# Allocation of the eight PSUM banks between the two tags, and the pacing of the last scan steps beside the output projection

A Trainium2 kernel in Tile, reviewed for correctness before it was run.

## The reference

~~~python
import jax, jax.numpy as jnp
from jax import lax
import numpy as np
D_MODEL = 1024
BATCH = 1
SEQ = 1024
DEPTH = 1
D_MIX = D_MODEL
D_CONV = D_MIX // 2
CONV_GROUPS = 8
CONV_GROUP_DIM = D_CONV // CONV_GROUPS
CONV_WIDTH = 3
GDN_HEADS = 4
GDN_HEAD_DIM = (D_MIX - D_CONV) // GDN_HEADS
GDN_WIDTH = GDN_HEADS * GDN_HEAD_DIM
GDN_CONV_WIDTH = 4
GDN_CHUNK = 64
D_FF = 2816
NORM_EPS = 1e-6
D_IN_PROJ = 3 * D_CONV + 4 * GDN_WIDTH + 2 * GDN_HEADS
kernel_name = 'hybrid_conv_gdn_macaron'
def rmsnorm(x, w, eps=NORM_EPS):
    xf = x.astype(jnp.float32)
    y = xf * lax.rsqrt(jnp.mean(xf * xf, axis=-1, keepdims=True) + eps)
    return (y * w.astype(jnp.float32)).astype(x.dtype)
def l2norm(x, eps=NORM_EPS):
    return x * lax.rsqrt(jnp.sum(x * x, axis=-1, keepdims=True) + eps)
def swiglu_ffn(x, w_in, w_out):
    gate, up = jnp.split(x @ w_in, 2, axis=-1)
    return (jax.nn.silu(gate) * up) @ w_out
def causal_depthwise_conv(x, w):
    K, C = w.shape
    return lax.conv_general_dilated(
        x, w[:, None, :].astype(x.dtype), window_strides=(1,), padding=[(K - 1, 0)],
        dimension_numbers=('NWC', 'WIO', 'NWC'), feature_group_count=C)
def short_conv_mixer(b_gate, c_gate, h, conv_w, out_gain):
    y = b_gate * causal_depthwise_conv(c_gate * h, conv_w)
    bsz, t, _ = y.shape
    y = rmsnorm(y.reshape(bsz, t, CONV_GROUPS, CONV_GROUP_DIM),
                out_gain.reshape(CONV_GROUPS, CONV_GROUP_DIM))
    return y.reshape(bsz, t, D_CONV)
def gated_delta_rule_chunked(q, k, v, g, beta):
    bsz, t, nh, dk = q.shape
    dv = v.shape[-1]
    c = GDN_CHUNK
    n = t // c
    q = q * (dk ** -0.5)
    to_chunks = lambda a: a.reshape(bsz, n, c, nh, a.shape[-1]).transpose(0, 3, 1, 2, 4)
    q, k, v = to_chunks(q), to_chunks(k), to_chunks(v)
    beta = beta.reshape(bsz, n, c, nh).transpose(0, 3, 1, 2)
    g = jnp.cumsum(g.reshape(bsz, n, c, nh).transpose(0, 3, 1, 2), axis=-1)
    k_beta = k * beta[..., None]
    v_beta = v * beta[..., None]
    causal = jnp.tril(jnp.ones((c, c), dtype=bool))
    strict = jnp.tril(jnp.ones((c, c), dtype=bool), -1)
    gdiff = g[..., :, None] - g[..., None, :]
    decay = jnp.exp(jnp.where(causal, gdiff, -jnp.inf))
    lower = jnp.where(strict, jnp.einsum('bhncd,bhnsd->bhncs', k_beta, k) * decay, 0.0)
    rhs = jnp.concatenate([v_beta, k_beta * jnp.exp(g)[..., None]], axis=-1)
    sol = lax.linalg.triangular_solve(lower, rhs, left_side=True, lower=True, unit_diagonal=True)
    u, w = sol[..., :dv], sol[..., dv:]
    attn_intra = jnp.where(causal, jnp.einsum('bhncd,bhnsd->bhncs', q, k) * decay, 0.0)
    q_dec = q * jnp.exp(g)[..., None]
    k_dec = k * jnp.exp(g[..., -1:] - g)[..., None]
    g_last = jnp.exp(g[..., -1])
    xs = tuple(jnp.moveaxis(a, 2, 0) for a in (q_dec, k_dec, u, w, attn_intra, g_last))
    def step(state, inp):
        q_c, k_c, u_c, w_c, a_c, gl = inp
        v_new = u_c - jnp.einsum('bhck,bhkv->bhcv', w_c, state)
        o_c = jnp.einsum('bhck,bhkv->bhcv', q_c, state) + jnp.einsum('bhcs,bhsv->bhcv', a_c, v_new)
        state = state * gl[..., None, None] + jnp.einsum('bhck,bhcv->bhkv', k_c, v_new)
        return state, o_c
    s0 = jnp.zeros((bsz, nh, dk, dv), jnp.float32)
    _, o = lax.scan(step, s0, xs)
    return o.transpose(1, 0, 3, 2, 4).reshape(bsz, t, nh, dv)
def gated_deltanet_mixer(q, k, v, z, b, a, conv_w, A_log, dt_bias, norm_w):
    bsz, t, _ = q.shape
    qkv = jax.nn.silu(causal_depthwise_conv(jnp.concatenate([q, k, v], axis=-1), conv_w))
    q, k, v = jnp.split(qkv.astype(jnp.float32), 3, axis=-1)
    heads = lambda a_: a_.reshape(bsz, t, GDN_HEADS, GDN_HEAD_DIM)
    q, k, v = l2norm(heads(q)), l2norm(heads(k)), heads(v)
    beta = jax.nn.sigmoid(b.astype(jnp.float32))
    g = -jnp.exp(A_log.astype(jnp.float32)) * jax.nn.softplus(a.astype(jnp.float32) + dt_bias.astype(jnp.float32))
    o = gated_delta_rule_chunked(q, k, v, g, beta)
    o = rmsnorm(o, norm_w) * jax.nn.silu(heads(z).astype(jnp.float32))
    return o.reshape(bsz, t, GDN_WIDTH).astype(z.dtype)
def setup_inputs(seed: int = 0) -> dict:
    key = jax.random.key(seed)
    ks = jax.random.split(key, 20)
    nrm = lambda k_, shape, fan_in: jax.random.normal(k_, shape, jnp.float32) * (fan_in ** -0.5)
    gain = lambda k_, shape: 1.0 + 0.05 * jax.random.normal(k_, shape, jnp.float32)
    L = DEPTH
    return {
        'x': jax.random.normal(ks[0], (BATCH, SEQ, D_MODEL), jnp.float32),
        'ffn1_norm': gain(ks[1], (L, D_MODEL)),
        'ffn1_w_in': nrm(ks[2], (L, D_MODEL, 2 * D_FF), D_MODEL),
        'ffn1_w_out': nrm(ks[3], (L, D_FF, D_MODEL), D_FF),
        'mix_norm': gain(ks[4], (L, D_MODEL)),
        'w_mix_in': nrm(ks[5], (L, D_MODEL, D_IN_PROJ), D_MODEL),
        'conv_short_w': nrm(ks[6], (L, CONV_WIDTH, D_CONV), CONV_WIDTH),
        'conv_out_norm': gain(ks[7], (L, D_CONV)),
        'gdn_conv_w': nrm(ks[8], (L, GDN_CONV_WIDTH, 3 * GDN_WIDTH), GDN_CONV_WIDTH),
        'gdn_A_log': jnp.log(jax.random.uniform(ks[9], (L, GDN_HEADS), jnp.float32, 1.0, 16.0)),
        'gdn_dt_bias': 1.0 + 0.1 * jax.random.normal(ks[10], (L, GDN_HEADS), jnp.float32),
        'gdn_out_norm': gain(ks[11], (L, GDN_HEAD_DIM)),
        'w_mix_out': nrm(ks[12], (L, D_MIX, D_MODEL), D_MIX),
        'ffn2_norm': gain(ks[13], (L, D_MODEL)),
        'ffn2_w_in': nrm(ks[14], (L, D_MODEL, 2 * D_FF), D_MODEL),
        'ffn2_w_out': nrm(ks[15], (L, D_FF, D_MODEL), D_FF),
        'final_norm': gain(ks[16], (D_MODEL,)),
    }
def reference(x, ffn1_norm, ffn1_w_in, ffn1_w_out, mix_norm, w_mix_in, conv_short_w, conv_out_norm,
              gdn_conv_w, gdn_A_log, gdn_dt_bias, gdn_out_norm, w_mix_out, ffn2_norm, ffn2_w_in,
              ffn2_w_out, final_norm):
    sizes = [D_CONV, D_CONV, D_CONV, GDN_WIDTH, GDN_WIDTH, GDN_WIDTH, GDN_WIDTH, GDN_HEADS, GDN_HEADS]
    splits = np.cumsum(sizes)[:-1].tolist()
    h = x
    for layer in range(DEPTH):
        h = h + 0.5 * swiglu_ffn(rmsnorm(h, ffn1_norm[layer]), ffn1_w_in[layer], ffn1_w_out[layer])
        u = rmsnorm(h, mix_norm[layer]) @ w_mix_in[layer]
        cb, cc, ch, gq, gk, gv, gz, gb, ga = jnp.split(u, splits, axis=-1)
        y_conv = short_conv_mixer(cb, cc, ch, conv_short_w[layer], conv_out_norm[layer])
        y_gdn = gated_deltanet_mixer(gq, gk, gv, gz, gb, ga, gdn_conv_w[layer], gdn_A_log[layer],
                                     gdn_dt_bias[layer], gdn_out_norm[layer])
        h = h + jnp.concatenate([y_conv, y_gdn], axis=-1) @ w_mix_out[layer]
        h = h + 0.5 * swiglu_ffn(rmsnorm(h, ffn2_norm[layer]), ffn2_w_in[layer], ffn2_w_out[layer])
    return rmsnorm(h, final_norm)
_drawn_inputs = setup_inputs
def setup_inputs(seed=0):
    import zlib
    import numpy as np
    out = dict(_drawn_inputs(seed))
    spreads = {}
    factors = {'gdn_A_log': 3.363, 'gdn_dt_bias': 8.0, 'gdn_out_norm': 3.82, 'ffn2_norm': 3.404}
    for name, (base, spread) in spreads.items():
        noise = np.random.default_rng([zlib.crc32(name.encode()), seed]).standard_normal(out[name].shape)
        drawn = base * np.exp(spread * noise) if base else spread * noise
        out[name] = __import__('jax').numpy.asarray(drawn.astype(out[name].dtype))
    for name, factor in factors.items():
        out[name] = (out[name] * factor).astype(out[name].dtype)
    return out
~~~

## The kernel before

This version deadlocked:

~~~text
DeadlockException: Deadlock detected!
Tile whi_5056 (needed by I-5058, InstTensorCopy from kernel.py::88) is waiting for a slot of tag 'whi' (without tag= or offset=, a tile's tag is its name) of pool 'wp' (bufs=7); all of that tag's slots are held by whi_4874, whi_4902, whi_4930, whi_4958, whi_4978, whi_5010, whi_5032.
Tile ps_ps_4985 (needed by I-4995, InstMatmult from kernel.py::160) is waiting for a slot of tag 'mm' of pool 'pp' (bufs=3); all of that tag's slots are held by ps_ps_4043, ps_ps_4045, ps_ps_4983.
Tile raw_5072 (needed by I-5073, InstDMACopy from kernel.py::83) is waiting for a slot of tag 'raw' (without tag= or offset=, a tile's tag is its name) of pool 'wp' (bufs=8); all of that tag's slots are held by raw_4920, raw_4946, raw_4948, raw_4966, raw_4968, raw_4998, raw_5000, raw_5048.
If the tiles on a line above must be live at the same time, raise bufs= for their tag or give some of them another tag.
  line 1351, in kernel: with _tile.TileContext(nc) as tc:
~~~

Parts that the change does not touch are left out, as marked.

~~~python
from contextlib import ExitStack
import concourse.bass as bass
import concourse.tile as tile
from concourse import mybir
from concourse._compat import with_exitstack
F32 = mybir.dt.float32
F32R = mybir.dt.float32r
AF = mybir.ActivationFunctionType
ALU = mybir.AluOpType
P = 128
D = 1024
T = 1024
KT = D // P
KH = KT // 2
HALF = 512
NH = T // HALF
FF = 2816
NJ = FF // P
NK = NJ // 2
HEADS = 4
C = 128
NCH = T // C
CPH = NCH // NH
EPS = 1e-6
SLOTS = 56
RAWS = 8
WBUFS = 7
TEMPS = 21
AHEAD_PREP, AHEAD_LOAD = 4, 9
BLK = 32
NB = C // BLK
PACE = (2.7, 2.05)
EARLY = 5
INSIDE = 2
SUM_STEP = 4
C_ID, C_LE, C_GT, C_ONE = 0, 128, 256, 384
C_IND = 512
C_PN = C_IND + 2
C_PP = C_PN + 8
NCONST = C_PP + 8
V_N = {"ffn1": 0, "mix": 8, "ffn2": 16, "final": 24}
V_CS = 32
V_CO = V_CS + 12
V_GC = V_CO + 4
V_AL = V_GC + 48
V_DT = V_AL + 4
V_GN = V_DT + 4
NVEC = V_GN + 1
@with_exitstack
def tile_hybrid(
    ctx: ExitStack,
    tc: tile.TileContext,
    xT: bass.AP,
    xtok: bass.AP,
    w1_in: bass.AP,
    w1_out: bass.AP,
    w_qkv: bass.AP,
    w_ba: bass.AP,
    w_z: bass.AP,
    w_cv: bass.AP,
    w_mo: bass.AP,
    w2_in: bass.AP,
    w2_out: bass.AP,
    cst: bass.AP,
    eye: bass.AP,
    vec: bass.AP,
    out: bass.AP,
):
    nc = tc.nc
    PS = bass.MemoryType.PSUM
    const = ctx.enter_context(tc.tile_pool(name="const", bufs=1))
    dram = ctx.enter_context(tc.tile_pool(name="dram", bufs=1, space=bass.MemoryType.DRAM))
    wp = ctx.enter_context(tc.tile_pool(name="wp", bufs=1))
    xp = ctx.enter_context(tc.tile_pool(name="xp", bufs=1))
    def slot(dt, name):
        return xp.tile([P, HALF], dt, name=name, tag="s", bufs=SLOTS)
    def raw_tile(name="raw"):
        return wp.tile([P, HALF], F32, name=name, tag="raw", bufs=RAWS)
    def tt_tile(name):
        return wp.tile([P, HALF], F32, name=name, tag="tt", bufs=4)
    def load(src):
        raw = raw_tile()
        tc.keep_in_program_order(nc.sync.dma_start(out=raw, in_=src))
        return raw
    def split(src, alloc, names=("hi", "lo")):
        hi = alloc(F32R, names[0])
        lo = alloc(F32R, names[1])
        tc.keep_in_program_order(nc.scalar.copy(out=hi, in_=src))
        nc.vector.tensor_tensor(out=lo, in0=src, in1=hi.bitcast(F32), op=ALU.subtract)
        return hi, lo
    def wsplit(src):
        return split(src, lambda dt, name: wp.tile([P, HALF], dt, name=name, tag=name, bufs=WBUFS), ("whi", "wlo"))
    def pool_tt(out, in0, in1, op):
        tc.keep_in_program_order(nc.gpsimd.tensor_tensor(out=out, in0=in0, in1=in1, op=op))
    def dve_tt(out, in0, in1, op):
        nc.vector.tensor_tensor(out=out, in0=in0, in1=in1, op=op)
    tasks, done_to = [], [0, 0, 0]
    def task(run=None, prep=None, load=None):
        tasks.append((load, prep, run))
    def run_tasks(to=None, between=None):
        to = len(tasks) if to is None else to
        while done_to[2] < to:
            stage = 2
            if done_to[1] < min(done_to[2] + AHEAD_PREP + 1, len(tasks)):
                stage = 0 if done_to[0] < min(done_to[1] + AHEAD_LOAD - AHEAD_PREP + 1, len(tasks)) else 1
            f = tasks[done_to[stage]][stage]
            done_to[stage] += 1
            if f is not None:
                f()
            if stage < 2:
                continue
            if between is not None:
                between()
    scope = {}
    pp = ctx.enter_context(tc.tile_pool(name="pp", bufs=1, space=PS))
    turn = [0]
    def psum(name="ps"):
        tag = name
        if name == "ps":
            tag = "mm" if turn[0] % 8 in (1, 4, 7) else "aux"
            turn[0] += 1
        return pp.tile([P, 512], F32, name=f"ps_{name}", tag=tag, bufs={"mm": 3, "aux": 5}[tag])
    def temp4(dt, name):
        return scope["temp"](dt, name)
    def temp(dt, name):
        return temp4(dt, name)[:, 3:HALF + 3]
    vs = const.tile([P, NVEC], F32, name="vs")
    nc.scalar.dma_start(out=vs, in_=vec)
    cs = const.tile([P, NCONST], F32, name="cs")
    early = const.tile([P, 1], F32, name="early")
    nc.vector.memset(early, 0.0)
    nc.scalar.activation(out=early, in_=early, func=AF.Square)
    one = const.tile([P, 1], F32, name="one")
    nc.vector.memset(one, 1.0)
    ident = cs[:, C_ID:C_ID + P]
    le = cs[:, C_LE:C_LE + P]
    gt = cs[:, C_GT:C_GT + P]
    ones = cs[:, C_ONE:C_ONE + P]
    ind2 = cs[:, C_IND:C_IND + 2]
    pneg = cs[:, C_PN:C_PN + 8]
    ppn = cs[:, C_PP:C_PP + 8]
    def vcol(i):
        return vs[:, i:i + 1]
    def heads(ap):
        return ap.rearrange("p (h i) -> p h i", h=HEADS)
    def over_heads(ap):
        return ap.unsqueeze(1).broadcast_to([ap.shape[0], HEADS, ap.shape[1]])
    def along(ap, n=P):
        return ap.unsqueeze(2).broadcast_to([P, ap.shape[1], n])
    count, queue = [0], []
    def later(n, f):
        queue.append((count[0] + n, f))
    def tick():
        count[0] += 1
        due = [f for n, f in queue if n <= count[0]]
        queue[:] = [e for e in queue if e[0] > count[0]]
        for f in due:
            f()
    def mm3(ps, whi, wlo, xhi, xlo, start, stop):
        nc.tensor.matmul(out=ps, lhsT=whi, rhs=xhi, start=start, stop=False, skip_group_check=True)
        nc.tensor.matmul(out=ps, lhsT=whi, rhs=xlo, start=False, stop=False, skip_group_check=True)
        nc.tensor.matmul(out=ps, lhsT=wlo, rhs=xhi, start=False, stop=stop, skip_group_check=True)
        tick()
    def prod(ps, w, xs, start):
        for k in range(KH):
            ks = slice(k * P, (k + 1) * P)
            mm3(ps, w[0][:, ks], w[1][:, ks], xs[k][0], xs[k][1], start and k == 0, k == KH - 1)
    class Norm:
        def __init__(self, hh, bank="ps"):
            self.hh, self.acc, self.rb, self.bank, self.waiting = hh, None, None, bank, []
        def square(self, d, eng=None):
            sq = temp(F32, "sq") if self.acc is not None else slot(F32, "nacc")
            nc.scalar.activation(out=sq, in_=self.hh[d], func=AF.Square)
            if self.acc is not None:
                (eng or nc.gpsimd).tensor_tensor(out=self.acc, in0=self.acc, in1=sq, op=ALU.add)
            else:
                self.acc = sq
        def factor(self, total):
            ms = const.tile([P, 4], F32, name="ms", tag="ms", bufs=2)
            nc.vector.tensor_scalar(out=ms, in0=total, scalar1=1.0 / D, scalar2=EPS, op0=ALU.mult, op1=ALU.add)
            self.rs = const.tile([P, 4], F32, name="rs", tag="rs", bufs=4)
            nc.gpsimd.tensor_tensor(out=self.rs, in0=ms, in1=pneg[:, 0:4], op=ALU.pow)
        def reduce(self):
            cp = psum(self.bank)
            for b in range(4):
                tc.keep_in_program_order(
                    nc.tensor.matmul(out=cp[:, b:b + 1], lhsT=self.acc[:, b * P:(b + 1) * P], rhs=ones[:, 0:1],
                                     start=True, stop=True))
            self.factor(cp[:, 0:4])
        def as_they_land(self, idle):
            idle(34)
            for d in range(KT):
                sq = slot(F32, "sq")
                tc.keep_in_program_order(nc.scalar.activation(out=sq, in_=self.hh[d], func=AF.Square))
                if d:
                    nc.vector.tensor_tensor(out=self.acc, in0=self.acc, in1=sq, op=ALU.add)
                else:
                    self.acc = sq
            cp = psum(self.bank)
            for b in range(4):
                tc.keep_in_program_order(
                    nc.tensor.matmul(out=cp[:, b:b + 1], lhsT=self.acc[:, b * P:(b + 1) * P], rhs=one,
                                     start=True, stop=True))
            idle(6)
            self.factor(cp[:, 0:4])
        def row_square(self, i, tile_):
            if i == 0:
                self.tot = const.tile([P, 8], F32, name="tot")
            tc.keep_in_program_order(
                nc.scalar.activation(out=tile_, in_=tile_, func=AF.Square, accum_out=self.tot[:, i:i + 1]))
        def by_rows(self):
            tv = self.tot.rearrange("p (b i) -> p b i", i=2)
            both = const.tile([P, 4], F32, name="both")
            nc.vector.tensor_tensor(out=both, in0=tv[:, :, 0], in1=tv[:, :, 1], op=ALU.add)
            self.factor(both)
        def spread(self, pinned=True):
            self.rb = psum(self.bank)
            for b in range(4):
                tc.keep_in_program_order(
                    nc.tensor.transpose(out=self.rb[:, b * P:(b + 1) * P],
                                        in_=self.rs[:, b:b + 1].broadcast_to([P, P]), identity=ident))
            for f in self.waiting:
                f()
        def after(self, n, m):
            later(n, self.reduce)
            later(n + m, self.spread)
        def then(self, f):
            if self.rb is None:
                self.waiting.append(f)
            else:
                f()
    class Blocks:
        def __init__(self, h, which):
            self.h, self.g = h, V_N[which]
            self.s4, self.pending = [], []
            self.b = {n: [None] * KH for n in ("A11", "A12", "S1", "nS2", "S3", "S4", "A22")}
        def gain(self, d):
            return vcol(self.g + d)
        def norm1(self, rb, d):
            hd_ = self.h[0][d]
            nc.vector.scalar_tensor_tensor(out=hd_, in0=hd_, scalar=self.gain(d), in1=rb,
                                           op0=ALU.mult, op1=ALU.mult)
        def split1(self, d):
            self.b["A11" if d < KH else "A12"][d % KH] = split(self.h[0][d], slot)
        def begin2(self, k):
            h2 = self.h[1]
            tc.keep_in_program_order(
                nc.scalar.activation(out=h2[k], in_=h2[k], func=AF.Copy, scale=self.gain(k)))
            nc.vector.scalar_tensor_tensor(out=h2[k], in0=h2[k + KH], scalar=self.gain(k + KH), in1=h2[k],
                                           op0=ALU.mult, op1=ALU.add)
        def need(self, k):
            while self.b["S1"][k] is None:
# ... lines 253 to 412 left out
    G_BLOCKS = ("A11", "A12", "A22", "S1", "nS2", "S3", "S4")
    def ffn_in(x, norms, w_in, name, start=None):
        gs = {}
        g_dr = {n: [dram.tile([P, HALF], F32, name=f"{name}{n}{k}") for k in range(NK)] for n in G_BLOCKS}
# ... lines 417 to 519 left out
    def scoped(stack, name, temps=0):
        scope["sb"] = stack.enter_context(tc.tile_pool(name=name, bufs=1))
        scope["temp"] = lambda dt, n: scope["sb"].tile([P, HALF + 4], dt, name=n, tag="t", bufs=temps)
# ... lines 523 to 529 left out
    h_dr = [[dram.tile([P, HALF], F32, name=f"h_dr{hf}{d}") for d in range(KT)] for hf in range(NH)]
    with ExitStack() as stack:
# ... lines 532 to 537 left out
        def first_heads(pairs):
# ... lines 539 to 551 left out
            zero = const.tile([P, HALF], mybir.dt.bfloat16, name="zero")
# ... lines 553 to 613 left out
        rb2 = const.tile([P, HALF], F32, name="rb2")
        nm[1].then(lambda: nc.scalar.copy(out=rb2, in_=nm[1].rb))
        wba2 = const.tile([P, 12, 16], F32R, name="wba2")
        def split_ba():
            wba = const.tile([P, 12, 8], F32, name="wba")
# ... lines 619 to 622 left out
        ba = const.tile([P, NCH, 8], F32, name="ba")
# ... lines 624 to 632 left out
        def finish_ba(hf, bas):
# ... lines 634 to 638 left out
            bl = const.tile([P, CPH, 8], F32, name="bl", tag="bl", bufs=1)
# ... lines 640 to 644 left out
        def small(name, n=NCH * HEADS):
            return const.tile([P, n], F32, name=name, tag=name)
        def ch(ap):
            return ap.rearrange("p (c e) -> p c e", e=HEADS)
        ghi, glo = (const.tile([P, NCH * HEADS], F32R, name=n) for n in ("ghi", "glo"))
        mask = const.tile([P, 2 * P], F32R, name="mask")
# ... lines 651 to 653 left out
        for i in range(2):
            yf = const.tile([P, HEADS * P], F32, name=f"yf{i}")
            nc.gpsimd.memset(yf, 0.0)
            yfull.append(yf)
            xs = const.tile([64, HEADS * 64], F32, name=f"x64{i}")
# ... lines 659 to 662 left out
        def gates():
# ... lines 664 to 667 left out
            nc.vector.tensor_tensor(out=ch(ya), in0=ba[:, :, 4:8],
                                    in1=vs[:, V_DT:V_DT + 4].unsqueeze(1).broadcast_to([P, NCH, HEADS]), op=ALU.add)
            ny = small("ny")
            nc.vector.tensor_scalar(out=ny, in0=ya, scalar1=-1.0, scalar2=None, op0=ALU.mult)
# ... lines 672 to 690 left out
            nc.vector.tensor_tensor(out=ch(gcol), in0=ch(gcol),
                                    in1=ealog.unsqueeze(1).broadcast_to([P, NCH, HEADS]), op=ALU.mult)
            nc.vector.tensor_copy(out=ghi, in_=gcol)
            nc.vector.tensor_tensor(out=glo, in0=gcol, in1=ghi.bitcast(F32), op=ALU.subtract)
        qkv_dr = [[dram.tile([CPH, P, HEADS, C], F32, name=f"qkv_dr{g}{hf}") for hf in range(NH)] for g in range(3)]
        v_dr = [dram.tile([P, HALF + 3], F32, name=f"v_dr{n}") for n in range(HEADS)]
        u_dr = [dram.tile([P, HALF + 3], F32, name=f"u_dr{n}") for n in range(12)]
# ... lines 698 to 743 left out
    z_dr = [dram.tile([P, HEADS, HALF], F32, name=f"z_dr{hf}") for hf in range(NH)]
    y_dr = [[[dram.tile([P, 2, HALF], F32, name=f"y_dr{part}{hf}{pr}") for pr in range(2)]
             for hf in range(NH)] for part in range(2)]
    with ExitStack() as stack:
        scoped(stack, "mx")
        mx = scope["sb"]
        def halo(dt, name):
            return mx.tile([P, HALF + 4], dt, name=name, tag="halo", bufs=5)
# ... lines 752 to 766 left out
        def gt_tile(name, bufs=None):
            if name not in ring:
                return mx.tile([P, HEADS * P], F32, name=name, tag=name, bufs=bufs)
            used[name] = used.get(name, -1) + 1
            return ring[name][used[name] % len(ring[name])]
        def col(name, n=HEADS):
            return mx.tile([P, n], F32, name=name, tag=name, bufs=2)
# ... lines 774 to 777 left out
        def flip(src):
            ps = psum("aux")
            for t in range(HEADS):
                sl = slice(t * P, (t + 1) * P)
# ... lines 782 to 787 left out
        def small_tile(name, bufs=2):
            return mx.tile([P, HEADS * BLK], F32, name=name, tag=name, bufs=bufs)
# ... lines 790 to 801 left out
        stash = [{n: dram.tile([P, HEADS * P], F32, name=f"st_{n}{c}") for n in ("kg", "qg", "v", "kd", "at", "lt")}
                 for c in range(NCH)]
        diag_l = [dram.tile([CPH, HEADS, P, BLK], F32, name=f"diag_l{g}") for g in range(NH)]
        diag_x = [dram.tile([CPH, HEADS, P, BLK], F32, name=f"diag_x{g}") for g in range(NH)]
# ... lines 806 to 808 left out
        def build(c):
# ... lines 810 to 819 left out
            yield
            pd = psum("aux")
            for i, r in enumerate(r0):
                nc.tensor.matmul(out=pd, lhsT=mask[:, 0:P], rhs=r, start=(i == 0), stop=(i == 1))
            pe = psum("aux")
            for i, r in enumerate(r0):
                nc.tensor.matmul(out=pe, lhsT=mask[:, P:2 * P], rhs=r, start=(i == 0), stop=(i == 1))
# ... lines 827 to 834 left out
            for t in range(HEADS):
                junk = mx.tile([P, P], F32, name="junk", tag="junk", bufs=1)
# ... lines 837 to 845 left out
            yield
            pk = psum("aux")
            per_head(pk, kT, kT)
            lt = gt_tile("lt")
# ... lines 850 to 858 left out
            yield
            pq = psum("aux")
            per_head(pq, kT, qT)
            at = dec
# ... lines 863 to 868 left out
            for t in range(HEADS):
                junk = mx.tile([P, P], F32, name="junk", tag="junk", bufs=1)
# ... lines 871 to 889 left out
        def solve(g):
# ... lines 891 to 898 left out
            for j in range(BLK - 1):
                lrow, xrow = ((t[j // hr][:, j % hr * BLK:(j % hr + 1) * BLK]) for t in (lb, xb))
                for i in range(2):
# ... lines 902 to 905 left out
                    tmp = mx.tile([nb, hr * hr], F32, name="sv", tag="sv", bufs=1)
# ... lines 907 to 917 left out
        def finish(c):
# ... lines 919 to 933 left out
            for r in range(NB):
                nc.scalar.copy(out=yv[rows(r), :, rows(r)], in_=hd(yc)[rows(r)])
            pl = psum("aux")
            blocks(pl, ((0, 1), (2, 3)), lambda t, r, d: lt[rows(r), t * P + d * BLK:t * P + (d + 1) * BLK],
                   compact(xc))
# ... lines 939 to 942 left out
            yield
            px = psum("aux")
            blocks(px, ((1, 1),), compact(yc), compact(pm))
            nc.vector.tensor_copy(out=xv[rows(1), :, rows(0)], in_=hd(px[:, 0:HEADS * BLK])[rows(1)])
            py = psum("aux")
            blocks(py, ((1, 0), (3, 2)), compact(pm), compact(yc))
            for r in (0, 2):
                nc.vector.tensor_copy(out=yv[rows(r), :, rows(r + 1)], in_=hd(py[:, 0:HEADS * BLK])[rows(r)])
            yield
            pl = psum("aux")
            for t in range(HEADS):
                nc.tensor.matmul(out=pl[64:128, t * 64:(t + 1) * 64], lhsT=lt[0:64, t * P + 64:t * P + 128],
                                 rhs=xs[:, t * 64:(t + 1) * 64], start=True, stop=True, tile_position=(0, 64))
            p64 = mx.tile([P, HEADS * 64], F32, name="p64", tag="p64", bufs=1)
            nc.vector.tensor_scalar(out=p64[64:128], in0=pl[64:128, 0:HEADS * 64], scalar1=-1.0, scalar2=None,
                                    op0=ALU.mult)
            yield
            py = psum("aux")
            for t in range(HEADS):
                nc.tensor.matmul(out=py[0:64, t * 64:(t + 1) * 64], lhsT=p64[64:128, t * 64:(t + 1) * 64],
# ... lines 963 to 969 left out
        def scan(c):
# ... lines 971 to 973 left out
            if state is not None:
                pr = psum("aux")
                per_head(pr, kg, state)
                nc.vector.tensor_tensor(out=v, in0=v, in1=pr, op=ALU.subtract)
                yield
            pw = psum("aux")
            per_head(pw, y, v)
            vn = v
            nc.vector.tensor_tensor(out=heads(vn), in0=heads(pw), in1=along(bk2), op=ALU.mult)
            yield
            if c < NCH - 1:
                pu = psum("aux")
                per_head(pu, kd, vn)
                new = gt_tile("state", 2)
# ... lines 988 to 995 left out
                yield
            po = psum("aux")
            for t in range(HEADS):
                sl = slice(t * P, (t + 1) * P)
# ... lines 1000 to 1008 left out
            for t in range(HEADS):
                junk = mx.tile([P, P], F32, name="junk", tag="junk", bufs=1)
# ... lines 1011 to 1028 left out
        def conv_norm(acc, t, hf):
            sq = mx.tile([P, HALF], F32, name="sq", tag="cs", bufs=3)
            nc.scalar.activation(out=sq, in_=acc, func=AF.Square)
            def reduce():
                pc2 = psum("mm")
                for b in range(4):
                    nc.tensor.matmul(out=pc2[:, 2 * b:2 * b + 2], lhsT=sq[:, b * P:(b + 1) * P], rhs=ind2,
                                     start=True, stop=True)
                ms = mx.tile([P, 8], F32, name="cms", tag="cms", bufs=2)
                nc.vector.tensor_scalar(out=ms, in0=pc2[:, 0:8], scalar1=1.0 / 64, scalar2=EPS,
                                        op0=ALU.mult, op1=ALU.add)
                rs = mx.tile([P, 8], F32, name="crs", tag="crs", bufs=2)
                nc.gpsimd.tensor_tensor(out=rs, in0=ms, in1=pneg[:, 0:8], op=ALU.pow)
                later(16 if t < 3 else 8, lambda: scale(rs))
            def scale(rs):
                rw = mx.tile([P, HALF], F32, name="rw", tag="cs", bufs=3)
                nc.scalar.copy(out=rw.rearrange("p (e i) -> p e i", i=64), in_=along(rs, 64))
                rb = psum("mm")
                for b in range(4):
                    nc.tensor.transpose(out=rb[:, b * P:(b + 1) * P], in_=rw[:, b * P:(b + 1) * P], identity=ident)
# ... lines 1049 to 1053 left out
        def unit_steps(evac):
# ... lines 1055 to 1057 left out
            for hf in range(NH):
                ps = psum("mm")
                for k in range(KT):
                    wk, ks = w[k // KH], slice(k % KH * P, (k % KH + 1) * P)
# ... lines 1062 to 1066 left out
        def z_steps():
            for t in range(HEADS):
                def evac(hf, ps):
                    s = mx.tile([P, HALF], F32, name="s", tag="cs", bufs=3)
# ... lines 1071 to 1074 left out
        def conv_steps():
            for t in range(4):
                ccs, us, accs = [], [], []
                def evac_c(hf, ps):
                    cc = mx.tile([P, HALF], F32, name="cc", tag="cs", bufs=3)
                    nc.scalar.copy(out=cc, in_=ps)
                    ccs.append(cc)
                def evac_h(hf, ps):
# ... lines 1083 to 1085 left out
                    else:
                        nc.vector.tensor_copy(out=u[:, 0:2], in_=us[0][:, HALF:HALF + 2])
                    nc.vector.tensor_tensor(out=u[:, 2:HALF + 2], in0=ps, in1=ccs[hf], op=ALU.mult)
                    us.append(u)
                    wc = V_CS + 3 * t
                    acc = mx.tile([P, HALF], F32, name="acc", tag="acc", bufs=3)
                    nc.scalar.activation(out=acc, in_=u[:, 2:HALF + 2], func=AF.Copy, scale=vcol(wc + 2))
                    for i in range(2):
                        nc.vector.scalar_tensor_tensor(out=acc, in0=u[:, i:i + HALF], scalar=vcol(wc + i), in1=acc,
                                                       op0=ALU.mult, op1=ALU.add)
                    accs.append(acc)
                def evac_b(hf, ps):
                    nc.vector.tensor_tensor(out=accs[hf], in0=ps, in1=accs[hf], op=ALU.mult)
                    conv_norm(accs[hf], t, hf)
                for evac in (evac_c, evac_h, evac_b):
                    yield from unit_steps(evac)
        def others():
            yield from z_steps()
            yield from conv_steps()
        def late_convs():
            first = [(n, 0, v_dr[n - 8]) for n in (10, 11)]
            for n, hf, src in first + [(n, 1, u_dr[n]) for n in (4, 5, 6, 7, 0, 1, 2, 3, 8, 9, 10, 11)]:
                u = halo(F32, "u")
                nc.sync.dma_start(out=u[:, 0:HALF + 3], in_=src)
                yield
                conv4(n, hf, u, mx.tile([P, HALF], F32, name="cv", tag="acc", bufs=3))
                yield
        late = late_convs()
        rest = others()
        owed = [0.0]
        def pump(n):
            owed[0] += n
            while owed[0] >= 1:
                owed[0] -= 1
                if next(rest, rest) is rest:
                    tick()
        def pipeline(gens, lag):
            gens, live = list(gens), []
            while gens or live:
                if gens and (not live or live[-1][1] >= lag):
                    live.append([gens.pop(0), 0])
                for e in list(live):
                    if next(e[0], live) is live:
                        live.remove(e)
                    else:
                        e[1] += 1
                        yield
        scanned = set()
        def inverse_and_scan(c):
            if c == CPH:
                for _ in side:
                    pass
            yield from finish(c)
            yield from scan(c)
            scanned.add(c)
        def drive(main, n_main, side, n_side):
            for _ in main:
                pump(n_main)
                for _ in range(n_side):
                    next(side, None)
        def second_half():
            for _ in pipeline([build(c) for c in (6, 7)], 6):
                pump(PACE[1])
                yield
            solving = solve(1)
            for _ in solving:
                next(solving, None)
                yield
        rings(qT=3, kT=3, vT=3, v=2, dec=3, kd=2, lt=2, eb=2)
        for _ in range(6):
            next(late)
        def beside_builds():
            yield from late
            while CPH - 1 not in solvable:
                yield
            solving = solve(0)
            for _ in solving:
                next(solving, None)
                yield
        side = beside_builds()
        drive(pipeline([build(c) for c in range(CPH + 2)], 3), PACE[0], side, 1)
        for _ in side:
            pass
        gd_tiles.append(mx.tile([P, HALF], F32, name="gd2"))
        rings(qT=2, kT=2, vT=1, v=1, dec=1, kd=1, lt=1, eb=1, kg=2, qg=2, vs=2, kds=2, at=2, lts=1, zt=1, ot=1)
        side = second_half()
        scans = pipeline([inverse_and_scan(c) for c in range(NCH)], 5)
        next(scans)
        pump(7)
        while CPH - 1 not in scanned:
            next(scans)
            pump(PACE[1])
            next(side, None)
        h2 = [[None] * KT for _ in range(NH)]
        h2_dr = [[dram.tile([P, HALF], F32, name=f"h2_dr{hf}{d}") for d in range(KT)] for hf in range(NH)]
        x2 = Blocks(h2, "ffn2")
        norms2 = [Norm(h2[0], "mm"), Norm(h2[1])]
        def mix_out(part, hf, last, also=None):
            bank = "mm"
            ys, w = [], {}
            def loads(u):
                if u == 0:
                    ys[:] = [load(y_dr[part][hf][k // 2][:, k % 2, :]) for k in range(4)]
                w[u] = [load(w_mo[part, u][:, i * HALF:(i + 1) * HALF]) for i in range(2)]
            def ready(u):
                if u == 0:
                    ys[:] = [split(y, slot) for y in ys]
                w[u] = [wsplit(r) for r in w[u]]
                if not last:
                    for d in (2 * u, 2 * u + 1):
                        h2[hf][d] = slot(F32, "h2")
                        tc.keep_in_program_order(nc.scalar.dma_start(out=h2[hf][d], in_=h_dr[hf][d]))
            def run(u, dd):
                d = 2 * u + dd
                ps = psum(bank)
                for k in range(4):
                    wk, sl = w[u][k // 2], slice((k % 2 * 2 + dd) * P, (k % 2 * 2 + dd + 1) * P)
                    mm3(ps, wk[0][:, sl], wk[1][:, sl], *ys[k], k == 0, k == 3)
                hn = h2[hf][d]
                nc.vector.tensor_tensor(out=hn, in0=ps, in1=hn, op=ALU.add)
                if last:
                    norms2[hf].square(d, nc.vector if hf else None)
                    nc.sync.dma_start(out=h2_dr[hf][d], in_=hn)
                    if hf == 1 and d >= KH:
                        x2.begin2(d - KH)
            for u in range(4):
                task(lambda u=u: run(u, 0), lambda u=u: ready(u), lambda u=u: loads(u))
                task(lambda u=u: run(u, 1), also and (lambda u=u: also(u)))
        run_tasks()
        def between():
            for _ in range(2):
                next(scans, None)
        n_first = len(tasks)
        task(lambda: [None for _ in rest])
        mix_out(1, 0, False)
        run_tasks(n_first + 5, between)
        mix_out(0, 0, True)
        task(lambda: norms2[0].after(8, 4))
        norms2[0].then(lambda: [x2.norm1(norms2[0].rb, d) for d in range(KT)])
        mix_out(0, 1, False)
        run_tasks(len(tasks), between)
        for _ in scans:
            pass
        while queue:
            tick()
        mix_out(1, 1, True, lambda u: [x2.split1(d) for d in (2 * u, 2 * u + 1)])
        n_mix = len(tasks)
        task(lambda: norms2[1].after(8, 4))
        g_dr = ffn_in(x2, norms2, w2_in, "f2")
        run_tasks(n_mix)
    with ExitStack() as stack:
        scoped(stack, "f2", TEMPS)
        acc, fill = residual(h2_dr)
        last = [Norm(acc[hf]) for hf in range(NH)]
        def pre_scaled(d):
            return d % 3 == 1
        def gain(hf, d):
            a = acc[hf][d]
            nc.scalar.activation(out=a, in_=a, func=AF.Copy, scale=vcol(V_N["final"] + d))
        def scale_out(hf, cut=slice(0, HALF)):
            rb = temp(F32, "rbs")
            nc.scalar.copy(out=rb[:, cut], in_=last[hf].rb[:, cut])
            for d in range(KT):
                a = acc[hf][d][:, cut]
                if pre_scaled(d):
                    nc.gpsimd.tensor_tensor(out=a, in0=a, in1=rb[:, cut], op=ALU.mult)
                else:
                    nc.vector.scalar_tensor_tensor(out=a, in0=a, scalar=vcol(V_N["final"] + d),
                                                   in1=last[hf].rb[:, cut], op0=ALU.mult, op1=ALU.mult)
                nc.sync.dma_start(out=out[hf, d][:, cut], in_=a)
        def out_t1():
            for d in range(KT):
                last[0].square(d)
            last[0].after(14, 4)
            last[0].then(lambda: [gain(0, d) for d in range(KT) if pre_scaled(d)] and scale_out(0))
        def out_t2(d):
            if d == KH - 1:
                last[1].held = temp(F32, "sq")
                nc.scalar.activation(out=last[1].held, in_=acc[1][d], func=AF.Square)
            else:
                last[1].square(d, nc.vector)
            if pre_scaled(d):
                gain(1, d)
        ffn_out(acc, fill, g_dr, w2_out, out_t1, out_t2, by_tile=True)
        run_tasks()
        sums = [psum() for _ in range(2)]
        rbs = [psum() for _ in range(2)]
        ends = [temp(F32, "rbs") for _ in range(2)]
        for n, src in enumerate((last[1].acc, last[1].held)):
            for b in range(4):
                nc.tensor.matmul(out=sums[b // 2][:, b % 2:b % 2 + 1], lhsT=src[:, b * P:(b + 1) * P],
                                 rhs=ones[:, 0:1], start=(n == 0 and b % 2 == 0), stop=(n == 1),
                                 skip_group_check=True)
        for i in range(2):
            ms, rs = (const.tile([P, 2], F32, name=f"{n}{i}") for n in ("last_ms", "last_rs"))
            nc.vector.tensor_scalar(out=ms, in0=sums[i][:, 0:2], scalar1=1.0 / D, scalar2=EPS,
                                    op0=ALU.mult, op1=ALU.add)
            nc.gpsimd.tensor_tensor(out=rs, in0=ms, in1=pneg[:, 0:2], op=ALU.pow)
            for b in range(2):
                nc.tensor.transpose(out=rbs[i][:, b * P:(b + 1) * P], in_=rs[:, b:b + 1].broadcast_to([P, P]),
                                    identity=ident)
            nc.scalar.copy(out=ends[i][:, 0:2 * P], in_=rbs[i][:, 0:2 * P])
        for i in range(2):
            two = slice(2 * i * P, (2 * i + 2) * P)
            for d in (0, 1, 2, 3, 4, 5, 6, 7):
                a = acc[1][d][:, two]
                if pre_scaled(d):
                    pool_tt(a, a, ends[i][:, 0:2 * P], ALU.mult)
                else:
                    nc.vector.scalar_tensor_tensor(out=a, in0=a, scalar=vcol(V_N["final"] + d),
                                                   in1=rbs[i][:, 0:2 * P], op0=ALU.mult, op1=ALU.mult)
                if i:
                    (nc.scalar if d in (1, 2, 5, 7) else nc.sync).dma_start(out=out[1, d], in_=acc[1][d])
        while queue:
            tick()
def _constants(np):
    a = np.arange(P)
    cols = [np.eye(P), a[:, None] <= a[None, :], a[:, None] > a[None, :], np.ones((P, P))]
    cols.append(a[:, None] // 64 == np.arange(2)[None, :])
    cols.append(np.full((P, 8), -0.5))
    cols.append(np.where(np.arange(8) < HEADS, 0.5, -0.5)[None, :] + np.zeros((P, 8)))
    return np.concatenate([np.asarray(c, np.float32) for c in cols], axis=1)
def kernel(**inputs):
    import numpy as np
    import concourse.bacc as _bacc
    import concourse.tile as _tile
    from concourse.bass_utils import run_bass_kernel_spmd as _run
    a = {k: np.asarray(v) for k, v in inputs.items()}
    def chan(v):
        return v.reshape(-1, P).T
    def w_in(w):
        w = w.reshape(KT, P, 2, NJ, P).transpose(3, 2, 1, 0, 4)
        return w.reshape(NJ, 2, P, KT * P)
    def col_tiles(w):
        n = w.shape[1] // P
        return w.reshape(KT, P, n, P).transpose(2, 1, 0, 3).reshape(n, P, KT * P)
    wm = a["w_mix_in"][0]
    vec = [chan(a["ffn1_norm"][0]), chan(a["mix_norm"][0]), chan(a["ffn2_norm"][0]), chan(a["final_norm"]),
           a["conv_short_w"][0].reshape(3, 4, P).transpose(2, 1, 0).reshape(P, 12),
           chan(a["conv_out_norm"][0]),
           a["gdn_conv_w"][0].reshape(4, 12, P).transpose(2, 1, 0).reshape(P, 48),
           np.broadcast_to(a["gdn_A_log"][0][None, :], (P, 4)),
           np.broadcast_to(a["gdn_dt_bias"][0][None, :], (P, 4)),
           a["gdn_out_norm"][0][:, None]]
    arrays = {
        "xT": a["x"][0].T.reshape(KT, P, NH, HALF).transpose(2, 0, 1, 3),
        "xtok": a["x"][0][HALF:].reshape(KH, P, 2, HALF),
        "w1_in": w_in(a["ffn1_w_in"][0]),
        "w1_out": a["ffn1_w_out"][0].reshape(NJ, P, D),
        "w_qkv": col_tiles(wm[:, 1536:3072]),
        "w_ba": wm[:, 3584:3592].reshape(KT, P, 8).transpose(1, 0, 2),
        "w_z": col_tiles(wm[:, 3072:3584]),
        "w_cv": col_tiles(wm[:, 0:1536]),
        "w_mo": a["w_mix_out"][0].reshape(2, 4, P, 4, 2 * P).transpose(0, 3, 2, 1, 4).reshape(2, 4, P, 1024),
        "w2_in": w_in(a["ffn2_w_in"][0]),
        "w2_out": a["ffn2_w_out"][0].reshape(NJ, P, D),
        "cst": _constants(np),
        "eye": np.broadcast_to(np.eye(BLK, dtype=np.float32).reshape(1, BLK * BLK), (64, BLK * BLK)),
        "vec": np.concatenate(vec, axis=1),
    }
    arrays = {k: np.ascontiguousarray(v) for k, v in arrays.items()}
    nc = _bacc.Bacc("TRN2", target_bir_lowering=False, num_devices=1, dynamic_dma_scratch_size=1024)
    args = [nc.dram_tensor(k, v.shape, mybir.dt.from_np(v.dtype), kind="ExternalInput").ap()
            for k, v in arrays.items()]
    out = nc.dram_tensor("out_0_dram", (NH, KT, P, HALF), F32, kind="ExternalOutput").ap()
# ... lines 1351 to 1356 left out
~~~

## The change

The kernel shares eight PSUM banks between two tags: the mixer's z, conv and output projections ask for "mm", its chunk algebra asks for "aux", and the FFN phases draw from both through a running counter. The change gives each tag four banks and lets the counter alternate between them, so every run of four accumulators takes two banks from each tag. It also slows the interleaving of scan steps with the output projection to one step per task once chunk 6 has been scanned. The last chunk's serial chain is then spread over more matmul work.

~~~diff
--- before.py
+++ after.py
@@ -116,11 +116,11 @@
     turn = [0]
     def psum(name="ps"):
         tag = name
         if name == "ps":
-            tag = "mm" if turn[0] % 8 in (1, 4, 7) else "aux"
+            tag = ("mm", "aux")[turn[0] % 2]
             turn[0] += 1
-        return pp.tile([P, 512], F32, name=f"ps_{name}", tag=tag, bufs={"mm": 3, "aux": 5}[tag])
+        return pp.tile([P, 512], F32, name=f"ps_{name}", tag=tag, bufs=4)
     def temp4(dt, name):
         return scope["temp"](dt, name)
     def temp(dt, name):
         return temp4(dt, name)[:, 3:HALF + 3]
@@ -1212,9 +1212,9 @@
                 task(lambda u=u: run(u, 0), lambda u=u: ready(u), lambda u=u: loads(u))
                 task(lambda u=u: run(u, 1), also and (lambda u=u: also(u)))
         run_tasks()
         def between():
-            for _ in range(2):
+            for _ in range(1 if NCH - 2 in scanned else 2):
                 next(scans, None)
         n_first = len(tasks)
         task(lambda: [None for _ in rest])
         mix_out(1, 0, False)
~~~

## The check

The check is the build for the chip, then a run in the instruction-level simulator with its race detector on. The run must end, and the outputs must be finite and agree with the reference within bounds. The ways it can end:

A. it passes
B. a data race: two accesses to the same memory (SBUF, PSUM or DRAM) that nothing orders, a PSUM bank conflict among them
C. a semaphore race: a wait that different increments can meet, or an increment or clear that is not ordered with a wait and can change what the wait sees
D. deadlock or hang: instructions wait on each other for ever, whether the build finds the cycle, the simulator stops, or the run times out
E. NaN or inf turns up in an output or on the way
F. wrong values: finite, but they differ from the reference by more than the check allows
G. a read of memory that was never written or still holds another tile's data, or an access out of bounds
H. the build refuses the kernel: no space, an operand or instruction that the hardware rules do not allow, or a check of the builder such as low-precision accumulation
I. the chip stops the program with an error

## The review, before the run

**Bank budget.** A [P, 512] fp32 tile fills one 2 KiB bank, and the Trainium skill's page "PSUM — Partial Sum Buffer" gives eight banks per partition. The old split was 3 + 5 and the new one is 4 + 4, so the pool still fits exactly.

**The old deadlock.** `kernel.py::160` is the first matmul of `mm3`. If the four accumulators are `ps_ps_4982` to `4985` and each takes three matmuls, the fourth starts at 4986 + 9 = 4995. That is exactly the reported instruction.
- Four tiles are therefore allocated together, and 4983 and 4985 drew "mm". Under `turn % 8 in (1, 4, 7)` only positions 7 and 1 are two apart, so the group sat on 6, 7, 0, 1.
- `ps_ps_4043` and `ps_ps_4045` have the same spacing, so an earlier group on the same positions was still open.
- Two such groups need four "mm" banks and there were three. The `whi` and `raw` waits follow from that stall, since weight splits and loads run ahead.

**The same place after the change.** With `("mm", "aux")[turn[0] % 2]`, any four consecutive calls take two of each tag, whatever the starting offset. Two open groups need 4 mm + 4 aux, which is exactly the pool. The group between them must already have been evacuated, because its "mm" tile is not among the listed holders. This cycle is gone.

**Where a slot cycle could still appear.** `reduce` and `spread` of a `Norm` with bank "ps" each take a bank, and `rb` is held until its readers finish. In the second FFN `last[0].after(14, 4)` places these inside `ffn_out`. If two groups of four were open then, a ninth bank would be needed. The total was eight before as well, and `out_t1` suggests that the first token half is finished by then. The body of `ffn_out` is not shown, so this place deserves the least trust. `ffn_in` is also hidden, and a strict held/temporary alternation there could load one tag.

**Mixer, aux 5 → 4.** `build` has `pd` and `pe` live together. `pk`, `pq`, `pl`, `px`, `py`, `pr`, `pw` and `pu` are each filled and, as far as shown, evacuated within one generator step. Interleaved generators mostly hold none across a yield; `po` may be held longer. Four looks enough.

**Mixer, mm 3 → 4.** `unit_steps`, `conv_norm`, `mix_out` and `norms2[0]` only gain room.

**Pacing.** `scanned` receives 6 when `scan(6)` ends, so `range(1 if NCH - 2 in scanned else 2)` slows only the tail.
- The first stretch runs 5 tasks and the second runs the remaining 21, so up to 26 calls of `between` occur. `for _ in scans: pass` then drains what is left.
- `mix_out(1, 1, ...)`, the only reader of `y_dr[1][1]`, is queued after that drain. Look-ahead stops at `len(tasks)`, so its loads cannot be emitted early.
- `mix_out(1, 0, ...)` is queued after `while CPH - 1 not in scanned`, so chunks 0–3 are written first.
- The visible scan matmuls do not call `tick()`. The delayed `conv_norm` callbacks and `norms2[0].after(8, 4)` therefore keep their timing.

**Ordering and races.** No manual semaphore is visible in the shown code. Tile orders conflicting accesses to a tile, and PSUM by bank. The change adds no engine and no new pair of accessors.

**PSUM flags.** In the final sums, `start` is set only for column 0 of each bank on the first pass. Column 1 then finds its bits clear and overwrites. Each `sums[i]` has its own bank.

**Operands and numerics.** The visible GpSimd operations read SBUF, for example `ends` rather than `rbs`. No arithmetic is changed. Decays come from masked segment sums, so large gates underflow to zero rather than cancel.

Chances: A 0.76, B 0.03, C 0.01, D 0.12, E 0.01, F 0.03, G 0.02, H 0.02, I 0.00.
Forecast: A

## The result

The version passed the check. It also gave the right result on a Trainium2 chip.

## Why

**What the earlier run decides.** Line 160, counted from `turn = [0]` at line 116, is the first matmul of `mm3`. In code order the holders `ps_ps_4043` and `ps_ps_4045` come first, then `ps_ps_4983`, then the waiter, `ps_ps_4985` with I-4995. That matmul waited for one of those three to leave tag "mm".

The numbers fit four accumulators, 4982 to 4985, with three matmuls each from 4986, so 4995 is the fourth tile's first matmul. On that reading `ps_ps_4983` belongs to the same group and is still accumulating beside it. Reading 4982 and 4984 as "aux" members is an inference.

The other two waits come later in code order and fit as consequences. Matmuls stuck behind I-4995 keep `whi` slots, so I-5058 cannot split a weight. Unsplit weights keep `raw` slots, so I-5073 cannot load.

**Why four and four holds.** The old test put "mm" on positions 1, 4 and 7 of eight. A group on 6, 7, 0, 1 drew two "mm" and two "aux". Two such groups need four "mm" banks and had three, while their other four tiles fit in the five "aux" banks.

With `tag = ("mm", "aux")[turn[0] % 2]`, any four consecutive calls draw two of each. Two groups fit `bufs=4` exactly on both tags. The total stays at eight banks, which the Trainium skill's "PSUM — Partial Sum Buffer" gives as all there are. Putting the spare bank back on "aux" while keeping three for "mm" would restore the shortage for two open groups (not run). A fifth bank on either tag exceeds PSUM (not run).

**Four "aux" banks in the mixer.** `build` allocates `pd` and `pe` without a yield between them. The other visible "aux" tiles are mostly one per generator step, with scans and builds interleaved. The passing build shows that four suffice. It does not show whether any are spare.

**The pacing.** `range(1 if NCH - 2 in scanned else 2)` changes only when scan steps are emitted. Whatever remains is drained by `for _ in scans: pass`, which stands before `mix_out(1, 1, True, ...)`, the reader of `y_dr[1][1]`. Moving that drain below the call and the `run_tasks` that follows would let loads of `y_dr[1][1]` be emitted before any of its writes that still remained (not run). `mix_out(1, 0, False)` follows `while CPH - 1 not in scanned`, so chunks 0 to 3 are finished first.

**Numbers.** The change alters no operand and no start flag. In the final sums `start=(n == 0 and b % 2 == 0)` clears a bank once. The second column then overwrites, and the `held` pass adds. A start on both columns in the first pass would clear column 0's bit, so the `held` pass would overwrite its partial sum (not run).

**Not settled.** The two edits were run together. Waiter and holders are all named `ps_ps`, so they were drawn by the counter, while the paced `mix_out` asks for "mm" by name. That points to the bank split as the cure, but no run isolates it. What kept 4043 and 4045 alive, and which FFN they belong to, is not shown.

## On a chip

The check's race detector already looks for PSUM bank conflicts that nothing orders. A simulator pass leaves open real timing. Here the result on a Trainium2 chip was also right, so for that run the question is closed. No timing is shown, so whether the new pacing helps is open.

## The review in hindsight

The forecast was right. The deciding step was reading the earlier deadlock as arithmetic: "Two such groups need four "mm" banks and there were three", followed by "any four consecutive calls take two of each tag, whatever the starting offset". That replaced a general worry about slots by a count that can be checked against the printed tile numbers.

The drain before `mix_out(1, 1, ...)` closed the pacing edit, and the count of 5 and 21 tasks is correct.

One step was thinner than its wording. The closing claim that decays come from masked segment sums and underflow rather than cancel was stated as settled, though the printed lines show only the masked matmuls into `pd` and `pe`. It did not bear on the outcome, because the change touches no arithmetic.

The review named `ffn_out` as the place of least trust and kept 0.12 for a deadlock. That was a fair margin, since two groups and one `Norm` bank would need nine.

## What to carry to other kernels

When a rotating counter assigns buffers to tags, count how many of each tag one group of live tiles draws at every starting offset, then add up the draws of the groups that can be open together, and of any tiles that ask for a tag by name. A total that fits can still deadlock if the split between tags is uneven for some offset. In a deadlock report with several waits, order them by number and look first at the earliest waiter, since full load and split rings may only be its consequence.
